# A change to a kernel

A Trainium2 kernel in raw Bass. Each change is traced through the code before it is run; then its result is given, and at the end why.

## The inputs

From the reference program:

~~~python
D_MODEL = 2048
BATCH = 1
SEQ = 256
DEPTH = 1
HEAD_DIM = 128
NSA_HEADS = 8
NSA_KV_HEADS = 2
NSA_GROUP = NSA_HEADS // NSA_KV_HEADS
CMP_BLOCK = 32
CMP_STRIDE = 16
SEL_BLOCK = 64
N_SEL = 16
WINDOW = 512
SEL_QUERY_BLOCK = 64
FORCE_BONUS = 1e4
DSA_HEADS = 8
KV_LATENT = 256
IDX_HEADS = 4
IDX_DIM = 64
DSA_TOPK_MAX = 256
QUERY_BLOCK = 128
GMLP_GROUPS = 8
GMLP_GROUP_DIM = 128
GMLP_WIDTH = GMLP_GROUPS * GMLP_GROUP_DIM
GMLP_CHUNK = 128
N_BRANCHES = 3
BRANCH_WIDTH = D_MODEL // 2
KV_COLS = NSA_KV_HEADS * HEAD_DIM
IN_SPLITS = (NSA_HEADS * HEAD_DIM,
             KV_COLS, KV_COLS,
             KV_COLS, KV_COLS,
             KV_COLS, KV_COLS,
             NSA_HEADS * 3,
             DSA_HEADS * HEAD_DIM,
             KV_LATENT,
             IDX_HEADS * IDX_DIM,
             IDX_DIM,
             IDX_HEADS,
             2 * GMLP_WIDTH,
             N_BRANCHES * D_MODEL)
IN_COLS = sum(IN_SPLITS)
N_GROUPS = 4
EXPERTS_PER_GROUP = 4
~~~

The reference program's inputs, by name, type and shape:

~~~text
x: float32 [1, 256, 2048]
w_in: float32 [1, 2048, 12380]
cmp_w1: float32 [1, 2, 4096, 128]
cmp_w2: float32 [1, 2, 128, 128]
cmp_pe: float32 [1, 2, 32, 128]
w_uk: float32 [1, 8, 256, 128]
w_uv: float32 [1, 8, 256, 128]
kv_norm_g: float32 [1, 256]
gmlp_ln_g: float32 [1, 1024]
gmlp_ln_b: float32 [1, 1024]
gmlp_w_s: float32 [1, 8, 128, 128]
gmlp_b_s: float32 [1, 8, 128]
w_branch: float32 [1, 3, 1024, 2048]
w_out: float32 [1, 2048, 2048]
ln1_g: float32 [1, 2048]
ln1_b: float32 [1, 2048]
router_group_w: float32 [1, 2048, 4]
router_group_b: float32 [1, 4]
router_expert_w: float32 [1, 2048, 16]
router_expert_b: float32 [1, 16]
expert_w_gate: float32 [1, 16, 2048, 512]
expert_w_up: float32 [1, 16, 2048, 512]
expert_w_down: float32 [1, 16, 512, 2048]
ln2_g: float32 [1, 2048]
ln2_b: float32 [1, 2048]
~~~

## The kernel

This version passes the check below. Parts that the changes do not touch are left out, as marked.

~~~python
from contextlib import ExitStack, contextmanager
import numpy as np
import concourse.bass as bass
from concourse import mybir
F32, F32R, I32 = mybir.dt.float32, mybir.dt.float32r, mybir.dt.int32
ALU, ACT, AX = mybir.AluOpType, mybir.ActivationFunctionType, mybir.AxisListType
P = 128
D = 2048
S = 256
T = S // P
KT = D // P
HEADS, KV, HD = 8, 2, 128
GROUP = HEADS // KV
# ... lines 14 to 24 left out
SLOTS = 64
# ... lines 26 to 36 left out
C_QB, C_CKV, C_QI, C_KI, C_UV, C_GM = 2584, 3608, 3864, 4120, 4188, 6236
# ... lines 38 to 42 left out
UNIT = 2048
RAW, SPLIT = 6, 2
QUADS = KT // 4
class Chain:
    def __init__(self, eng, sem):
        self.eng, self.sem, self.n, self.off = eng, sem, 0, 0
    def link(self, ins):
        self.n += 1
        ins.then_inc(self.sem, 1)
        self.eng.wait_ge(self.sem, self.off + self.n)
# ... lines 53 to 61 left out
def build(nc, A, out):
    offset = [1152]
    made = {}
    def at(name, off, shape, dt=F32):
        return nc.alloc_sbuf_tensor_at(name, shape, dt, offset=off)
    def sb(name, shape, dt=F32):
        size = -(-int(np.prod(shape[1:])) * 4 // 32) * 32
        off = offset[0]
        offset[0] += size
        assert offset[0] <= 229344, (name, offset[0])
        made[name] = off
        return at(name, off, shape, dt)
    with ExitStack() as ctx:
        def sem(name):
            return ctx.enter_context(nc.semaphore(name))
        w_in = A["w_in"][0]
        units = []
        def chunk_units(c0):
            for q in range(QUADS):
                src = w_in[q * 512:(q + 1) * 512, c0:c0 + 512].rearrange("(k p) n -> p k n", p=P)
# ... lines 82 to 92 left out
        w1u = len(units)
        for j in range(2):
            for q in range(2):
                src = A["cmp_w1"][0, j, q * 2048:(q + 1) * 2048, :].rearrange("(l p) m -> p l m", p=P)
                units.append((src, 16, P))
# ... lines 98 to 105 left out
        chunk("u1", C_UV + 512)
        U0 = len(units)
        NCH = len(chunks)
# ... lines 109 to 114 stand in the diff
        raw = sb("raw", [P, RAW, UNIT])
        whi = sb("whi", [P, SPLIT, UNIT], F32R)
        wlo = sb("wlo", [P, SPLIT, UNIT], F32R)
        xhi = sb("xhi", [P, KT, S], F32R)
        xlo = sb("xlo", [P, KT, S], F32R)
        acc = sb("acc", [P, T, D])
        o1 = sb("o1", [P, 2, HEADS, S], F32R)
# ... lines 122 to 127 stand in the diff
        ident = sb("ident", [P, P])
        dist = sb("dist", [P, 3 * P])
        ddsa = sb("ddsa", [P, 3 * P])
        distc = sb("distc", [P, T, NC + 1])
        slopes = sb("slopes", [P, HEADS])
        rowok = sb("rowok", [P, 1])
        gall = sb("gall", [P, GROUP, 12])
        sm = sb("sm", [P, T, NSM])
        qst = sb("qst", [P, 2, S])
        sP = sb("sP", [P, 4, 3 * P])
        sC = sb("sC", [P, 2, T, CG])
        pT = sb("pT", [P, 4, 512])
        khT = sb("khT", [P, 2, S])
        vh = sb("vh", [P, 2, T, HD])
        wuk = sb("wuk", [P, 2, 2, HD])
        wuv = sb("wuv", [P, 2, 2, HD])
        sig = sb("sig", [P, T, 512])
# ... lines 145 to 215 left out
        before, ones = carve(1, "before", [P, P]), carve(1, "ones", [P, P])
# ... lines 217 to 228 left out
        gb, gbT = at("gb", made["cT"], [2 * QUADS, 512]), carve(1, "gbT", [P, 2 * KT])
        wrg, wre = at("wrg", made["ddsa"], [P, KT, NG]), at("wre", made["dist"], [P, KT, NE])
        nmr = carve(1, "nmr", [P, T])
        wc = carve(1, "wc", [P, 2])
        assert small[1] <= made["pT"] + 8192
        main = [ctx.enter_context(nc.psum_tensor(f"main{j}", [P, 2, 512], F32)) for j in range(2)]
        att = ctx.enter_context(nc.psum_tensor("att", [P, 4, 512], F32))
        def sems(names):
# ... lines 237 to 243 stand in the diff
        x_ps, x_hi, x_lo, consts, part_hi, part_lo = sems("x_ps x_hi x_lo consts part_hi part_lo")
        part_in = [sem(f"part_in{k}") for k in range(4)]
        gn_in, pe_in, pe_ps, pe_out, w2_in, kvg_in, late_in = sems("gn_in pe_in pe_ps pe_out w2_in kvg_in late_in")
# ... lines 247 to 251 left out
        q_st, s_ps, s_max, s_exp, s_scaled = sems("q_st s_ps s_max s_exp s_scaled")
        p_ps, p_out, o_ps, o_hi, att_free = sems("p_ps p_out o_ps o_hi att_free")
        uk_in = [sem(f"uk_in{j}") for j in range(4)]
# ... lines 255 to 263 left out
        mlanded = [sem(f"mlanded{j}") if shared[j] is None else landed[shared[j]] for j in range(NP)]
# ... lines 265 to 299 left out
        def first_units(sp, some):
            for r in some:
                if r < 4:
                    sp.wait_ge(unit_used, U1)
                elif r < 6:
                    sp.wait_ge(m_ps, 8)
                elif r < 6 + RAW:
                    sp.wait_ge(lo_done, U1 + 11 + r - 6)
                else:
                    sp.wait_ge(unit_used, U1 + 4 * QUADS - (1 if r < 8 + RAW else 0))
# ... lines 310 to 331 left out
        def moe_pe(pe, residual_T, route):
# ... lines 333 to 360 left out
            pe.matmul(main[1][:, 1, 0:T * NE], ones[:], flat, start=True, stop=True).then_inc(r_ps, 1)
# ... lines 362 to 369 left out
            def scatter(c, before):
                pe.wait_ge(y_lo, before * 4 + c + 1)
                for t in range(T):
# ... lines 373 to 377 left out
                    pe.matmul(main[1][:, n % 2, :], rows, ylo[:, c % 2, :], start=False, stop=True).then_inc(sc_ps, 1)
            def last_scatter(c, m):
                pe.wait_ge(y_out, 1 + c)
                for n in range(T * c, T * c + T):
                    t, cols = blocks[n]
# ... lines 383 to 386 left out
            def step(m, turns=None):
                fixed = m if turns is None else None
                def unit(r):
                    j, value = landed_value(r, fixed, turns)
                    return mraw[j], mlanded[j], value
                def gate_up(q):
                    pe.wait_ge(xg_out, 1 + q + m * 4)
                    for w in range(2):
                        for a in range(2):
                            _, landed_, value = unit(4 * q + 2 * w + a)
                            pe.wait_ge(landed_, value)
                        for kk in range(4):
                            k = 4 * q + kk
                            for a in range(2):
                                src = unit(4 * q + 2 * w + a)[0]
                                half = slice(a * SLOTS, (a + 1) * SLOTS)
# ... lines 403 to 438 left out
                if turns is not None and turns[0] == "last":
                    pe.wait_ge(ht_out, 2 + m * 2)
                    for c in range(4):
                        for a in range(2):
                            _, landed_, value = unit(4 * QUADS + 2 * c + a)
                            pe.wait_ge(landed_, value)
                        for f in range(DE // P):
                            for a in range(2):
                                src = unit(4 * QUADS + 2 * c + a)[0]
                                half = slice(a * SLOTS, (a + 1) * SLOTS)
# ... lines 449 to 455 left out
                for f in range(DE // P):
                    if f % 2 == 0:
                        pe.wait_ge(ht_out, 1 + f // 2 + m * 2)
                    for a in range(2):
                        _, landed_, value = unit(4 * QUADS + 2 * f + a)
                        pe.wait_ge(landed_, value)
                    for c in range(4):
                        for a in range(2):
                            src = unit(4 * QUADS + 2 * f + a)[0]
                            half = slice(a * SLOTS, (a + 1) * SLOTS)
# ... lines 466 to 478 left out
        def act_tail(act, copy_T):
            copy_T(2)
            act.wait_ge(lt_ps, 1)
            act.activation(lgT[:], att[:, 3, 0:S], ACT.Copy).then_inc(lt_out, 1)
            act.activation(warm[:, 0:1], rowok[:], ACT.Sqrt)
            for t in range(T):
                act.wait_ge(t_ps, 4 + t)
                act.activation(xT[:, :, t * P:(t + 1) * P], att[:, t, :].rearrange("p (k s) -> p k s", s=P),
                               ACT.Copy).then_inc(t_out, 1)
# ... lines 488 to 499 left out
            def pair_step(m, final):
# ... lines 501 to 510 left out
                for j in range(2):
                    cols = slice(j * 256, (j + 1) * 256)
# ... lines 513 to 543 left out
        def dve_moe(dve, ch):
# ... lines 545 to 626 left out
            def add(m, n, t, cols):
                dve.wait_ge(sc_ps, n + 1 + m * 8)
                dve.tensor_tensor(out_acc[:, t, cols], out_acc[:, t, cols], main[1][:, n % 2, :], ALU.add).then_inc(sc_free, 1)
            def gated(m):
                dve.wait_ge(wsl_out, 1 + m)
                for j in range(2):
                    cols = slice(j * 256, (j + 1) * 256)
# ... lines 634 to 644 left out
            def final_adds(m):
# ... lines 646 to 655 left out
                dve.tensor_scalar(bag[:, :, 1], bag[:, :, 1], EPS, None, ALU.add).then_inc(l2_var, 1)
            def start_sum():
# ... lines 658 to 660 left out
                for t in range(T):
                    for q in range(QUADS):
                        cols = slice(q * 512, (q + 1) * 512)
# ... lines 664 to 688 left out
            def second(n):
                t, cols = blocks[n]
                dve.wait_ge(centred, n + 1)
                dve.scalar_tensor_tensor(out_acc[:, t, cols], out_acc[:, t, cols], rstd[:, t:t + 1], l2b[:, cols], ALU.mult,
                                         ALU.add).then_inc(out_ok, 1)
# ... lines 694 to 702 left out
        def dve_tail(dve, link, lo_at, merged):
            def residual(c):
                if c == 0:
                    dve.wait_ge(xr_in, 64)
                if c < 3:
                    dve.wait_ge(unit_used, U1 + (c + 1) * QUADS)
                cols = slice(c * 512, (c + 1) * 512)
                for t in range(T):
                    if c == 3:
                        if t == 0:
                            dve.wait_ge(rt_ok, 1)
                        else:
                            dve.wait_ge(unit_used, U1 + 4 * QUADS)
# ... lines 716 to 730 left out
            for u in range(U1 + 2, U1 + 16):
# ... lines 732 to 736 left out
                if u == U1 + 12:
                    dve.wait_ge(gw_ok, 1)
                    dve.tensor_reduce(sums[:, 0, :], wr[:, :, 0:NG + NE].rearrange("p k n -> p n k"), AX.X, ALU.add)
                    dve.tensor_reduce(sums[:, 1, :], bw[:].rearrange("p k n -> p n k"), AX.X, ALU.add).then_inc(gs_ok, 1)
# ... lines 741 to 750 left out
            dve.tensor_scalar(bag[:, :, 1], bag[:, :, 1], EPS, None, ALU.add).then_inc(l1_var, 1)
# ... lines 752 to 762 left out
        def _(sp):
            def load_x(q):
                cols = slice(q * 512, (q + 1) * 512)
                sp.dma_start(xin[:, :, cols], A["x"][0].rearrange("(t p) d -> p t d", p=P)[:, :, cols]).then_inc(x_in[q], 16)
            def load(u, slot, src, k, n, turn=None):
                if turn is None:
                    if u >= RAW:
                        sp.wait_ge(lo_done, u - RAW + 1)
                else:
                    sp.wait_ge(lo_done, turn)
                width = src.shape[-1]
                sp.dma_start(view(raw, slot, k, n)[:, :, 0:width], src).then_inc(landed[slot], 16)
            load_x(0)
            for k in range(4):
                sp.dma_start(raw[:, 0, k * 512:(k + 1) * 512], w_in[k * P:(k + 1) * P, C_CKV:C_CKV + 512]).then_inc(part_in[k], 16)
# ... lines 778 to 788 left out
            for b, n in enumerate(BR):
                with sp.Fori(0, 4) as i:
                    for j in range(UB):
                        u = U0 + b * 4 * UB + j
                        if j < QUADS:
                            src = w_in[j * 512:(j + 1) * 512, bass.ds(C_GM + n * D + i * 512, 512)]
                        else:
                            q = j - QUADS
                            col = (i + 4) % 4 * 512
                            src = A["w_branch"][0, n, q * 512:(q + 1) * 512, bass.ds(col, 512)]
# ... lines 799 to 810 left out
            for c in range(4):
                for q in range(QUADS):
                    u = U1 + c * QUADS + q
                    if u == U1 + 4:
                        sp.wait_ge(unit_used, U1 - 2)
# ... lines 816 to 819 left out
                    src = A["w_out"][0, q * 512:(q + 1) * 512, c * 512:(c + 1) * 512]
                    load(u, u % RAW, src.rearrange("(k p) n -> p k n", p=P), 4, 512)
            moe_loads(sp)
            for n, (t, cols) in enumerate(blocks):
                sp.wait_ge(out_ok, n + 1)
                sp.dma_start(out[0, t * P:(t + 1) * P, cols], out_acc[:, t, cols]).then_inc(out_done, 16)
            sp.wait_ge(out_done, 16 * len(blocks))
        @block.gpsimd
        def _(pool):
# ... lines 829 to 843 left out
            for h in range(HEADS):
                pool.memset(slopes[:, h:h + 1], 2.0 ** (-8.0 * (h + 1) / HEADS)).then_inc(consts, 1)
# ... lines 846 to 859 left out
            for t in range(T):
                pool.wait_ge(v_nrm, t + 1)
                ch.link(pool.tensor_tensor(vt[:, t, :], vt[:, t, :], lng[:], ALU.mult))
                pool.tensor_tensor(vt[:, t, :], vt[:, t, :], lnb[:], ALU.add).then_inc(v_ok, 1)
            pool.wait_ge(step_free, 9)
# ... lines 865 to 883 left out
        def _(pe):
# ... lines 885 to 904 left out
            def tokens(o, k, t, bh, bl, start, stop, skip=False):
                cols = slice(t * P, (t + 1) * P)
                return mm3(o, xhi[:, k, cols], xlo[:, k, cols], bh, bl, start, stop, skip)
            def features(o, k, wh, wl, start, stop, skip=False):
# ... lines 909 to 914 stand in the diff
                    pe.wait_ge(chunk_out, c - 1)
                return main[c % 2], chunks[name][1]
            def feature_chunk(name, hook=None):
                ps, u0 = start_chunk(name)
                for q in range(QUADS):
                    u = u0 + q
                    unit_ready(u)
                    wh, wl = view(whi, u % SPLIT, 4, 512), view(wlo, u % SPLIT, 4, 512)
# ... lines 923 to 928 left out
                    ins.then_inc(unit_used, 1)
                    if hook:
                        hook(u)
            def mixed_chunk(name, f0, t0, hook=None):
                ps, u0 = start_chunk(name)
# ... lines 934 to 940 stand in the diff
                    for kk in range(4):
                        k = 4 * q + kk
                        if u == 0:
                            if kk % 2 == 0:
                                pe.wait_ge(x_lo, kk // 2 + 1)
                            if kk < 3:
# ... lines 947 to 952 stand in the diff
                                     k == 0 and m == 0, k == KT - 1, True)
                        for t in range(T):
                            ins = tokens(ps[:, 1, t * 256:(t + 1) * 256], k, t, wh[:, kk, t0:t0 + 256],
# ... lines 956 to 958 left out
                    ins.then_inc(unit_used, 1)
                    if hook:
                        hook(u)
            def token_chunk(name, hook=None):
                ps, u0 = start_chunk(name)
                for q in range(QUADS):
                    u = u0 + q
                    unit_ready(u)
                    wh, wl = view(whi, u % SPLIT, 4, 512), view(wlo, u % SPLIT, 4, 512)
# ... lines 968 to 971 left out
                    ins.then_inc(unit_used, 1)
# ... lines 973 to 982 left out
            ins.then_inc(unit_used, 1)
            def index_key(u):
                if u == chunks["kcvc"][1]:
                    pe.wait_ge(pe_in, 16)
                    pe.transpose(att[:, 2, 0:2 * CMP], pein[:], ident[0:2 * CMP, 0:2 * CMP]).then_inc(pe_ps, 1)
                    pe.wait_ge(chunk_out, 2)
# ... lines 989 to 1015 left out
                    ins.then_inc(c_ps, 1)
            mixed_chunk("slc", 0, 256, latent_T)
            for j, (xh, xl) in enumerate(((xpkh, xpkl), (xpvh, xpvl))):
# ... lines 1019 to 1027 stand in the diff
                                  wl[:, l:l + LB, :].rearrange("p l m -> p (l m)"), q == 0 and l == 0,
                                  q == 1 and l == 16 - LB)
                    ins.then_inc(unit_used, 1)
            def compress2(u):
# ... lines 1032 to 1068 left out
                                            vt[:, c, g * HD:(g + 1) * HD], wsT[:, g, :], start=True, stop=True,
                                            skip_group_check=True)
                    ins.then_inc(mix_ps, 1)
            feature_chunk("qb1", spatial)
# ... lines 1073 to 1079 stand in the diff
                        if nsa:
                            c0 = q * (CW + P)
                            pe.matmul(att[:, 2 * a, c0 + CW:c0 + CW + n], rows, ksT[:, a, 0:n], start=(q == 0), stop=True,
# ... lines 1083 to 1089 left out
            def transposes(n_done, nsa):
                pe.wait_ge(s_scaled, n_done)
                for a in range(2):
                    for s_ in range(2 if nsa else 1):
                        seg = 2 * a + s_ if nsa else a
# ... lines 1095 to 1099 left out
            def values(n_done, nsa):
                pe.wait_ge(p_out, n_done)
# ... lines 1102 to 1118 left out
            def latent_kv(i, n_done):
                for a in range(2):
                    pe.wait_ge(uk_in[2 * a], 16 * n_done)
                    pe.wait_ge(uk_in[2 * a + 1], 16 * n_done)
# ... lines 1123 to 1132 left out
            def merged(c):
                pe.wait_ge(step_free, 10 + c)
                for j in (2 * c, 2 * c + 1):
                    if j >= 4:
                        pe.wait_ge(m_lo, j - 3)
                    for kk in range(2):
                        for t in range(T):
                            k = 2 * j + kk
                            ins = pe.transpose(att[:, j % 4, (kk * T + t) * P:(kk * T + t + 1) * P],
                                               acc[:, t, k * P:(k + 1) * P], ident[:])
                    ins.then_inc(m_ps, 1)
            def step(b, i):
                ub, it = U0 + b * 4 * UB, 4 * b
                src = (o1, o2, o1)[b]
                g, y = NCH % 2, (NCH + 1) % 2
# ... lines 1148 to 1154 stand in the diff
                            pe.wait_ge(att_free, 9)
                    pe.wait_ge(lo_done, u + 1 + i * UB)
                    wh, wl = view(whi, u % SPLIT, 4, 512), view(wlo, u % SPLIT, 4, 512)
                    for kk in range(4):
                        for t in range(T):
                            if j < QUADS:
                                k = 4 * j + kk
                                ins = tokens(main[g][:, t, :], k, t, wh[:, kk, :], wl[:, kk, :], k == 0, k == KT - 1)
                            else:
                                k = 4 * (j - QUADS) + kk
                                cols = slice(t * P, (t + 1) * P)
                                ins = mm3(main[y][:, t, :], src[:, 0, k, cols], src[:, 1, k, cols],
                                          wh[:, kk, :], wl[:, kk, :], k == 0, k == HEADS - 1)
                    ins.then_inc(unit_used, 1)
# ... lines 1169 to 1204 left out
            def route(c):
                pe.wait_ge(t_out, c + 1)
                pe.wait_ge(gw_ok, 1)
                for kk in range(4):
                    ins = pe.matmul(att[kk * RC:(kk + 1) * RC, 3, 0:S], wr[:, 4 * c + kk, :], xT[:, kk, :], start=(c == 0),
# ... lines 1210 to 1216 stand in the diff
                    pe.wait_ge(out_free, c - 1)
                for q in range(QUADS):
                    u = U1 + c * QUADS + q
                    unit_ready(u)
                    if c == 0:
                        pe.wait_ge(m_lo, 2 * q + 2)
                    wh, wl = view(whi, u % SPLIT, 4, 512), view(wlo, u % SPLIT, 4, 512)
                    last_unit = u == U1 + 4 * QUADS - 1
                    for j in range(4 * T):
                        kk, t = (j % 4, j // 4) if last_unit else (j // T, j % T)
                        k = 4 * q + kk
                        cols = slice(t * P, (t + 1) * P)
                        ins = mm3(ps[:, t, :], mhi[:, k, cols], mlo[:, k, cols], wh[:, kk, :], wl[:, kk, :],
# ... lines 1230 to 1233 left out
                    ins.then_inc(unit_used, 1)
# ... lines 1235 to 1254 left out
        def _(act):
            act.dma_start(pein[:], A["cmp_pe"][0].rearrange("a l d -> (a l) d")).then_inc(pe_in, 16)
            def hi(u, slot, turn=None, n=UNIT, wait=None):
                turn = turn if turn is not None else u // RAW
                act.wait_ge(landed[slot], 16 * (turn + (1 if slot else 0)))
                if wait is not None:
                    act.wait_ge(unit_used, wait)
                act.activation(whi[:, u % SPLIT, 0:n], raw[:, slot, 0:n], ACT.Copy).then_inc(hi_done, 1)
# ... lines 1263 to 1268 stand in the diff
                act.wait_ge(unit_used, last(name) + 1)
                ps = main[c % 2]
                flat = lambda ap: ap.rearrange("p a b -> p (a b)")
                if name == "small":
                    act.activation(smT[0:NSM, :], ps[0:NSM, 0, 0:S], ACT.Copy).then_inc(chunk_out, 1)
                elif name == "ckv":
                    act.activation(flat(ctm[:]), ps[:, 1, :], ACT.Copy).then_inc(ach, 1)
                    act.activation(flat(qiT[:]), ps[:, 0, :], ACT.Copy).then_inc(chunk_out, 1)
                elif name == "kcvc":
                    act.activation(flat(kcT[:]), ps[:, 0, :], ACT.Copy)
                    act.activation(flat(vcT[:]), ps[:, 1, :], ACT.Copy).then_inc(chunk_out, 1)
                elif name in ("slc", "win"):
                    k_, v_ = (ksT[:], vs) if name == "slc" else (kwx[:, :, CW:], vw)
                    act.activation(k_, ps[:, 0, :].rearrange("p (a s) -> p a s", a=KV), ACT.Copy)
                    act.activation(flat(v_[:]), ps[:, 1, :], ACT.Copy).then_inc(chunk_out, 1)
                elif name[0] == "q":
                    dst = qaT if name[1] == "a" else qbT
                    for j in range(2):
                        h = int(name[2]) * 4 + j * 2
                        ins = act.activation(flat(dst[:, h:h + 2, :]), ps[:, j, :], ACT.Copy, scale=HD ** -0.5)
                    ins.then_inc(chunk_out, 1)
                elif name[0] == "v":
                    for t in range(T):
                        ins = act.activation(vt[:, t, int(name[1]) * 512:(int(name[1]) + 1) * 512], ps[:, t, :],
                                             ACT.Gelu_apprx_tanh)
                    ins.then_inc(chunk_out, 1)
                else:
# ... lines 1296 to 1302 stand in the diff
                    after[last(name) + 2] = (lambda name=name: evacuate(name))
            def extra(u):
                if u == 7:
                    act.wait_ge(pe_ps, 1)
                    act.activation(peT[:], att[:, 2, 0:2 * CMP], ACT.Copy).then_inc(pe_out, 1)
# ... lines 1308 to 1318 left out
                if u == 12:
                    for j, (a, b) in enumerate(((xpk, xpkh), (xpv, xpvh))):
                        act.wait_ge(xp_sum, j + 1)
                        act.activation(b[:], a[:], ACT.Copy).then_inc(xp_hi, 1)
                if u == last("slc") + 3:
                    act.wait_ge(c_ps, 1)
                    act.activation(cT[:].rearrange("p c s -> p (c s)"), att[:, 2, :], ACT.Copy).then_inc(c_out, 1)
                if u == w1u + 5:
                    act.wait_ge(unit_used, w1u + 4)
# ... lines 1328 to 1342 left out
                if u == last("win") + 2:
                    act.wait_ge(cc_ps, 1)
                    act.activation(kwx[:, :, 0:NC], att[:, 3, 0:KV * NC].rearrange("p (a n) -> p a n", a=KV),
                                   ACT.Copy).then_inc(cc_out, 1)
# ... lines 1347 to 1350 left out
                if u == last("win") + 3:
                    for j in range(2):
                        act.wait_ge(ws_ps, j + 1)
                        act.activation(wsT[:, 4 * j:4 * j + 4, :].rearrange("p g t -> p (g t)"), att[:, j, :],
                                       ACT.Copy).then_inc(ws_out, 1)
# ... lines 1356 to 1358 left out
            def x_part(j):
                act.wait_ge(x_ps, j + 1)
                act.activation(xhi[:, 2 * j:2 * j + 2, :].rearrange("p k s -> p (k s)"),
                               att[:, j % 4, :], ACT.Copy).then_inc(x_hi, 1)
            def first_part(k):
# ... lines 1364 to 1369 stand in the diff
            for k in range(1, 4):
                first_part(k)
            x_part(2)
            x_part(3)
            for u in range(1, U0):
# ... lines 1375 to 1380 left out
                    act.dma_start(kvg[:], A["kv_norm_g"].to_broadcast([P, LAT])).then_inc(kvg_in, 16)
                    act.dma_start(ws[:], A["gmlp_w_s"][0].rearrange("g t s -> t g s")).then_inc(ws_in, 16)
                if u in after:
# ... lines 1384 to 1389 stand in the diff
            act.activation(o1[:, 0].rearrange("p h s -> p (h s)"), mixt[:].rearrange("p g s -> p (g s)"),
                           ACT.Copy).then_inc(oc_hi, 1)
            def exps(i, n_done, nsa):
                act.wait_ge(s_max, n_done)
                for a in range(2):
                    for s_ in range(2 if nsa else 1):
                        seg = 2 * a + s_ if nsa else a
# ... lines 1397 to 1400 left out
                        if nsa:
# ... lines 1402 to 1405 left out
            def merged(c):
                for j in (2 * c, 2 * c + 1):
                    act.wait_ge(m_ps, j + 1)
# ... lines 1409 to 1419 stand in the diff
                        act.dma_start(wuv[:, a], A["w_uv"][0, bass.ds(4 * a + i, 1)].rearrange("a (c p) d -> p (a c) d", p=P)).then_inc(uk_in[2 * a + 1], 16)
                for j in range(UB):
                    u = U0 + b * 4 * UB + j + 2
                    hi(u, u % RAW, turn=u // RAW + i * (UB // RAW), wait=u - 1 + i * UB)
                    if b == 0:
                        if j == 1:
                            exps(i, 1 + i, True)
                        if j == 3:
                            act.wait_ge(p_ps, 1 + i)
                            act.activation(pT[:, :, 0:3 * P], att[:, :, 0:3 * P], ACT.Copy)
                            act.activation(pT[:, 0, 3 * P:4 * P], att[:, 0, 3 * P:4 * P], ACT.Copy).then_inc(p_out, 1)
                    if b == 1:
                        if j == 0:
                            act.wait_ge(kv_ps, 1 + i)
                            act.activation(khT[:].rearrange("p a s -> p (a s)"), att[:, 2, :], ACT.Copy).then_inc(kh_out, 1)
                        if j == 1:
                            exps(i, 5 + i, False)
                        if j == 3:
                            act.wait_ge(p_ps, 5 + i)
                            act.activation(pT[:, 0:2, 0:3 * P], att[:, 0:2, 0:3 * P], ACT.Copy).then_inc(p_out, 1)
                    if b < 2 and j == 4:
                        act.wait_ge(o_ps, 4 * b + 1 + i)
                        for a in range(2):
# ... lines 1443 to 1448 stand in the diff
                            ins = act.activation(sig[:, t, :], main[NCH % 2][:, t, :], ACT.Sigmoid)
                        ins.then_inc(chunk_out, 1)
                    if b == 2 and isinstance(i, int) and 1 <= j < 4:
# ... lines 1452 to 1456 left out
            def copy_T(c):
                act.wait_ge(t_ps, c + 1)
                act.activation(xT[:].rearrange("p k s -> p (k s)"), att[:, 0:2, :].rearrange("p a s -> p (a s)"),
                               ACT.Copy).then_inc(t_out, 1)
            for u in range(U1 + 2, U1 + 16):
# ... lines 1462 to 1466 left out
                if u == U1 + QUADS + 3:
                    act.wait_ge(gb_ps, 1)
                    act.activation(gbT[:].rearrange("p (a q k) -> p a q k", a=2, k=4),
                                   att[:, 2, 0:2 * KT].rearrange("p (k a q) -> p a q k", k=4, a=2),
                                   ACT.Copy).then_inc(gb_out, 1)
            act_tail(act, copy_T)
        @block.vector
        def _(dve):
            ch = Chain(dve, dch)
            link = ch.link
            def lo(u, slot, value, n=UNIT):
                dve.wait_ge(hi_done, value)
# ... lines 1479 to 1484 stand in the diff
            def top_rounds(n):
                for _ in range(n):
                    for q in range(T):
                        link(dve.max(top8[:, q, :], qseg(score, q)))
                        link(dve.match_replace(qseg(score, q), top8[:, q, :], qseg(score, q), TAKEN))
            def extra(u):
# ... lines 1491 to 1509 left out
                if u == 8:
                    dve.wait_ge(c_ssq, 2)
                    dve.tensor_scalar(ssq[:], ssq[:], 1.0 / LAT, EPS, ALU.mult, ALU.add).then_inc(c_var, 1)
# ... lines 1513 to 1532 left out
                if u == 11:
                    dve.wait_ge(chunk_out, 3)
# ... lines 1535 to 1543 left out
                if u == 13:
                    for j, (a, b, c) in enumerate(((xpk, xpkh, xpkl), (xpv, xpvh, xpvl))):
                        dve.wait_ge(xp_hi, j + 1)
                        dve.tensor_tensor(c[:], a[:], b[:].bitcast(F32), ALU.subtract).then_inc(xp_lo, 1)
# ... lines 1548 to 1555 left out
                if u == last("v1") + 3:
                    dve.wait_ge(chunk_out, chunks["v1"][0] + 1)
# ... lines 1558 to 1564 left out
                    dve.tensor_scalar(bag[:, :, 1], bag[:, :, 1], EPS, None, ALU.add).then_inc(v_var, 1)
# ... lines 1566 to 1580 left out
                if u == last("u0") + 3:
                    dve.wait_ge(att_free, 1)
                    dve.wait_ge(chunk_out, chunks["u0"][0] + 1)
                    dve.tensor_tensor(mixt[:, 0:4, :], mixt[:, 0:4, :], uT[:, 0:4, :], ALU.mult).then_inc(mix_u, 1)
            def x_part(j):
                dve.wait_ge(x_hi, j + 1)
                dst = (slice(None), slice(2 * j, 2 * j + 2))
                dve.tensor_tensor(xlo[dst].rearrange("p k s -> p (k s)"), att[:, j % 4, :],
                                  xhi[dst].rearrange("p k s -> p (k s)").bitcast(F32), ALU.subtract).then_inc(x_lo, 1)
            def first_part(k):
                if k < 3:
                    dve.wait_ge(part_hi, k + 1)
                else:
                    dve.wait_ge(hi_done, 1)
                cols = slice(k * 512, (k + 1) * 512)
                ins = dve.tensor_tensor(wlo[:, 0, cols], raw[:, 0, cols], whi[:, 0, cols].bitcast(F32), ALU.subtract)
                ins.then_inc(part_lo if k < 3 else lo_done, 1)
# ... lines 1598 to 1604 left out
            for u in range(1, U0):
                lo_at(u)
                if u < 3:
                    x_part(2 * u + 2)
# ... lines 1609 to 1615 stand in the diff
            dve.tensor_tensor(o1[:, 1].rearrange("p h s -> p (h s)"), mixt[:].rearrange("p g s -> p (g s)"),
                              o1[:, 0].rearrange("p h s -> p (h s)").bitcast(F32), ALU.subtract).then_inc(step_free, 1)
            def softmax_in(i, n_done, nsa):
                dve.wait_ge(s_ps, n_done)
                dd = dist if nsa else ddsa
                for a in range(2):
                    sl = slopes[:, bass.ds(4 * a + i, 1)]
                    for q in range(T):
                        if nsa:
# ... lines 1625 to 1641 left out
            def softmax_out(i, n_done, nsa):
                dve.wait_ge(s_exp, n_done)
# ... lines 1644 to 1649 left out
                for a in range(2):
                    for s_ in range(2 if nsa else 1):
                        seg = 2 * a + s_ if nsa else a
# ... lines 1653 to 1656 left out
                        if nsa:
# ... lines 1658 to 1660 left out
            def merged(c):
                for j in (2 * c, 2 * c + 1):
                    dve.wait_ge(m_hi, j + 1)
                    dst = (slice(None), slice(2 * j, 2 * j + 2))
# ... lines 1665 to 1672 stand in the diff
                            softmax_in(i, 1 + i, True)
                        if j == 1:
                            softmax_out(i, 1 + i, True)
# ... lines 1676 to 1682 left out
                    if b < 2 and j == 4:
                        dve.wait_ge(o_hi, 4 * b + 1 + i)
                        dst = (o2, o1)[b]
                        for a in range(2):
# ... lines 1687 to 1702 stand in the diff
                with ch.loop(4 if b < 2 else 3, (3, 3, 1)[b]) as i:
                    step(b, i)
            step(2, 3)
# ... lines 1706 to 1725 left out
~~~

## The check

Each version is built for the chip and then run in the instruction-level simulator with its race detector on. The run must end, and the outputs must be finite and agree with the reference within bounds. A version can fail by a data race, a semaphore race, a deadlock, NaN or inf, wrong values, a read of memory that it has not written, or a refusal by the build. The simulator fills memory that was never written with NaN and refuses most reads of bytes that still belong to an earlier tile.

## Change 1, to the kernel above

~~~diff
--- before.py
+++ after.py
@@ -109,6 +109,7 @@
         UB = QUADS + 2
         BR = [2, 0, 1]
         U1 = U0 + NB * 4 * UB
+        HALVED = [1, *range(w1u, w1u + 5)]
         assert UB % RAW == 0 and UB % SPLIT == 0
         def last(name):
             return chunks[name][1] + (QUADS - 1 if name != "small" else 0)
@@ -122,6 +123,8 @@
         o2 = sb("o2", [P, 2, HEADS, S], F32R)
         qaT = sb("qaT", [P, HEADS, S])
         qbT = sb("qbT", [P, HEADS, S])
+        qall = at("qall", made["qaT"], [P, 2 * HEADS, S])
+        assert made["qbT"] == made["qaT"] + 8192
         ksT, kwx = sb("ksT", [P, KV, S]), sb("kwx", [P, KV, CW + S])
         vs, vw = sb("vs", [P, T, KV * HD]), sb("vw", [P, T, KV * HD])
         cT = sb("cT", [P, LAT // P, S])
@@ -237,7 +240,7 @@
             return (sem(n) for n in names.split())
         landed = [sem(f"landed{j}") for j in range(RAW)]
         hi_done, lo_done, unit_used = sems("hi_done lo_done unit_used")
-        chunk_out = sem("chunk_out")
+        chunk_out, u1_out = sem("chunk_out"), sem("u1_out")
         step_free = sem("step_free")
         pch, ach, dch = sems("pch ach dch")
         x_in = [sem(f"x_in{q}") for q in range(QUADS)]
@@ -909,6 +912,11 @@
                 return mm3(o, wh, wl, xhi[:, k, :], xlo[:, k, :], start, stop, skip)
             def unit_ready(u):
                 pe.wait_ge(lo_done, u + 1)
+            def half_ready(u, half):
+                if half == 0 and u in HALVED:
+                    pe.wait_ge(part_lo, 4 + HALVED.index(u))
+                else:
+                    unit_ready(u)
             def start_chunk(name):
                 c = chunks[name][0]
                 if c >= 2:
@@ -934,7 +942,7 @@
                 for q in range(QUADS):
                     u = u0 + q
                     if u:
-                        unit_ready(u)
+                        half_ready(u, 0)
                     if u and name == "ckv":
                         pe.wait_ge(x_lo, 2 * q + 2)
                     wh, wl = view(whi, u % SPLIT, 4, 512), view(wlo, u % SPLIT, 4, 512)
@@ -947,6 +955,8 @@
                                 pe.wait_ge(part_lo, kk + 1)
                             else:
                                 unit_ready(0)
+                        if kk == 2 and u in HALVED:
+                            half_ready(u, 1)
                         for m in range(2):
                             c = f0 + m * P
                             features(ps[:, 0, m * S:(m + 1) * S], k, wh[:, kk, c:c + P], wl[:, kk, c:c + P],
@@ -1019,9 +1029,10 @@
                 pe.wait_ge(xp_lo, j + 1)
                 for q in range(2):
                     u = w1u + 2 * j + q
-                    unit_ready(u)
                     wh, wl = view(whi, u % SPLIT, 16, P), view(wlo, u % SPLIT, 16, P)
                     for l in range(0, 16, LB):
+                        if l % 8 == 0:
+                            half_ready(u, l // 8)
                         cols = slice((q * 16 + l) * KV * NC, (q * 16 + l + LB) * KV * NC)
                         ins = mm3(att[0:LB * KV * NC, 3 - 2 * j, :], xh[:, cols], xl[:, cols],
                                   wh[:, l:l + LB, :].rearrange("p l m -> p (l m)"),
@@ -1073,7 +1084,7 @@
             feature_chunk("u0")
             feature_chunk("u1")
             def scores(n_done, nsa):
-                pe.wait_ge(q_st, n_done)
+                pe.wait_ge(q_st, n_done + (0 if nsa else 1))
                 for a in range(2):
                     for q in range(T):
                         n, rows = (q + 1) * P, qst[:, a, q * P:(q + 1) * P]
@@ -1148,7 +1159,7 @@
                 for j in range(UB):
                     u = ub + j
                     if j == 0:
-                        pe.wait_ge(chunk_out, NCH + it + i)
+                        pe.wait_ge(chunk_out, NCH - 1 + it + i)
                     if j == QUADS:
                         pe.wait_ge(step_free, 1 + it + i)
                         if b == 2:
@@ -1210,7 +1221,7 @@
                                     stop=(c == 2), skip_group_check=True)
                 if c == 2:
                     ins.then_inc(lt_ps, 1)
-            pe.wait_ge(chunk_out, NCH + 12)
+            pe.wait_ge(chunk_out, NCH + 11)
             for c in range(4):
                 ps = main[(NCH + c) % 2]
                 if c >= 2:
@@ -1263,6 +1274,13 @@
             def hi_at(u):
                 if u == SMALL:
                     act.wait_ge(gn_in, 16)
+                if u in HALVED:
+                    act.wait_ge(landed[u % RAW], 16 * (u // RAW + 1))
+                    if u >= SPLIT:
+                        act.wait_ge(unit_used, u - SPLIT + 1)
+                    for cols, done in ((slice(0, UNIT // 2), part_hi), (slice(UNIT // 2, UNIT), hi_done)):
+                        act.activation(whi[:, u % SPLIT, cols], raw[:, u % RAW, cols], ACT.Copy).then_inc(done, 1)
+                    return
                 hi(u, u % RAW, n=(KT * NSM if u == SMALL else UNIT), wait=u - SPLIT + 1 if u >= SPLIT else None)
             def evacuate(name):
                 c, u0 = chunks[name]
@@ -1296,7 +1314,7 @@
                     for j in range(2):
                         g = int(name[1]) * 4 + j * 2
                         ins = act.activation(flat(uT[:, g:g + 2, :]), ps[:, j, :], ACT.Gelu_apprx_tanh)
-                    ins.then_inc(chunk_out, 1)
+                    ins.then_inc(u1_out if name == "u1" else chunk_out, 1)
             after = {}
             for name in chunks:
                 if name != "u1":
@@ -1364,6 +1382,12 @@
                 act.wait_ge(part_in[k], 16)
                 ins = act.activation(whi[:, 0, k * 512:(k + 1) * 512], raw[:, 0, k * 512:(k + 1) * 512], ACT.Copy)
                 ins.then_inc(part_hi if k < 3 else hi_done, 1)
+            def queries(h):
+                for a in range(2):
+                    src = qall[:, GROUP * a + h, :] if isinstance(h, int) else \
+                        qall[:, bass.ds(h + GROUP * a, 1), :].rearrange("p a s -> p (a s)")
+                    ins = act.activation(qst[:, a, :], src, ACT.Copy)
+                ins.then_inc(q_st, 1)
             x_part(0)
             first_part(0)
             x_part(1)
@@ -1384,6 +1408,7 @@
                     after[u]()
                 extra(u)
             hi_at(U0)
+            queries(0)
             evacuate("u1")
             hi_at(U0 + 1)
             act.wait_ge(mix_u, 2)
@@ -1409,11 +1434,8 @@
                     act.activation(mhi[:, 2 * j:2 * j + 2, :].rearrange("p k s -> p (k s)"), att[:, j % 4, :],
                                    ACT.Copy).then_inc(m_hi, 1)
             def step(b, i):
-                if b < 2:
-                    for a in range(2):
-                        ins = act.activation(qst[:, a, :], (qaT, qbT)[b][:, bass.ds(4 * a + i, 1), :].rearrange("p a s -> p (a s)"),
-                                             ACT.Copy)
-                    ins.then_inc(q_st, 1)
+                if b == 1:
+                    queries(2 * GROUP + i)
                 if b == 1:
                     for a in range(2):
                         act.dma_start(wuk[:, a], A["w_uk"][0, bass.ds(4 * a + i, 1)].rearrange("a (c p) d -> p (a c) d", p=P)).then_inc(uk_in[2 * a], 16)
@@ -1443,6 +1465,8 @@
                             ins = act.activation((o2, o1)[b][:, 0, bass.ds(4 * a + i, 1), :].rearrange("p a s -> p (a s)"),
                                                  att[:, a, 0:S], ACT.Copy)
                         ins.then_inc(o_hi, 1)
+                    if b == 0 and j == 4:
+                        queries(i + 1)
                     if j == 3:
                         act.wait_ge(step_free, 4 * b + 1 + i)
                         for t in range(T):
@@ -1479,6 +1503,13 @@
                 dve.tensor_tensor(wlo[:, u % SPLIT, 0:n], raw[:, slot, 0:n], whi[:, u % SPLIT, 0:n].bitcast(F32),
                                   ALU.subtract).then_inc(lo_done, 1)
             def lo_at(u):
+                if u in HALVED:
+                    for cols, made_, value, done in ((slice(0, UNIT // 2), part_hi, 4 + HALVED.index(u), part_lo),
+                                                     (slice(UNIT // 2, UNIT), hi_done, u + 1, lo_done)):
+                        dve.wait_ge(made_, value)
+                        dve.tensor_tensor(wlo[:, u % SPLIT, cols], raw[:, u % RAW, cols], whi[:, u % SPLIT, cols].bitcast(F32),
+                                          ALU.subtract).then_inc(done, 1)
+                    return
                 lo(u, u % RAW, u + 1, KT * NSM if u == SMALL else UNIT)
             def qseg(tensor, q):
                 return tensor[:, P:3 * P] if q else tensor[:, 0:P]
@@ -1609,7 +1640,7 @@
                     x_part(2 * u + 3)
                 extra(u)
             lo_at(U0)
-            dve.wait_ge(chunk_out, NCH)
+            dve.wait_ge(u1_out, 1)
             dve.tensor_tensor(mixt[:, 4:8, :], mixt[:, 4:8, :], uT[:, 4:8, :], ALU.mult).then_inc(mix_u, 1)
             lo_at(U0 + 1)
             dve.wait_ge(oc_hi, 1)
@@ -1665,8 +1696,20 @@
                     dve.tensor_tensor(mlo[dst].rearrange("p k s -> p (k s)"), att[:, j % 4, :],
                                       mhi[dst].rearrange("p k s -> p (k s)").bitcast(F32), ALU.subtract).then_inc(m_lo, 1)
             def step(b, i):
+                def update(u):
+                    dve.wait_ge(chunk_out, NCH + 4 * b + i)
+                    dve.wait_ge(unit_used, u - 1 + i * UB)
+                    a_ = acc[:, :, bass.ds(i * 512, 512)]
+                    y = main[(NCH + 1) % 2]
+                    if b == 0:
+                        dve.tensor_tensor(a_, sig[:], y[:], ALU.mult).then_inc(step_free, 1)
+                    else:
+                        link(dve.tensor_tensor(sig[:], sig[:], y[:], ALU.mult))
+                        dve.tensor_tensor(a_, a_, sig[:], ALU.add).then_inc(step_free, 1)
                 for j in range(UB):
                     u = U0 + b * 4 * UB + j + 2
+                    if j == 5 and isinstance(i, int):
+                        update(u)
                     lo(u, u % RAW, u + 1 + i * UB)
                     if b == 0:
                         if j == 0:
@@ -1687,16 +1730,8 @@
                             ins = dve.tensor_tensor(dst[:, 1, bass.ds(4 * a + i, 1), :].rearrange("p a s -> p (a s)"), att[:, a, 0:S],
                                                     dst[:, 0, bass.ds(4 * a + i, 1), :].rearrange("p a s -> p (a s)").bitcast(F32), ALU.subtract)
                         ins.then_inc(att_free, 1)
-                    if j == 5:
-                        dve.wait_ge(chunk_out, NCH + 1 + 4 * b + i)
-                        dve.wait_ge(unit_used, u - 1 + i * UB)
-                        a_ = acc[:, :, bass.ds(i * 512, 512)]
-                        y = main[(NCH + 1) % 2]
-                        if b == 0:
-                            dve.tensor_tensor(a_, sig[:], y[:], ALU.mult).then_inc(step_free, 1)
-                        else:
-                            link(dve.tensor_tensor(sig[:], sig[:], y[:], ALU.mult))
-                            dve.tensor_tensor(a_, a_, sig[:], ALU.add).then_inc(step_free, 1)
+                    if j == 5 and not isinstance(i, int):
+                        update(u)
                     if b == 2 and isinstance(i, int) and 1 <= j < 4:
                         merged(j - 1)
             for b in range(NB):
~~~

### Trace

1. Hunks in order.
- `HALVED`: unit list, 1 and `w1u..w1u+4`.
- `qall`: alias over `qaT` and `qbT`, 16 heads.
- `u1_out`: one new semaphore.
- `half_ready`, `mixed_chunk`, the cmp_w1 loop: PE waits on `part_lo` for half 0 and on `lo_done` for half 1.
- `scores`: `q_st` wait is one higher for `nsa` false.
- PE `step` and output phase: `chunk_out` waits one lower.
- ACT `hi_at`: two half copies, `part_hi` then `hi_done`.
- `evacuate("u1")`: increments `u1_out`.
- `queries`: writes `qst`, increments `q_st`. It is called before `evacuate("u1")`, at b=0 j=4, and at the start of each b=1 step.
- DVE `lo_at`: two halves. The prefix waits on `u1_out`. `update` moves ahead of `lo` for integer `i` only.

2. Unit numbers. `index_key` waits `chunk_out` 2 at the first kcvc unit, so ckv and small precede it: ckv 0..3, small 4, kcvc 5..8. ACT's `u == 7` and DVE's `u == 11` with `chunk_out` 3 fit. slc is 9..12, so `w1u` = 13 and `HALVED` = [1, 13, 14, 15, 16, 17].

3. Does the new `landed` wait fit every slot? `hi` waits `16 * (turn + (1 if slot else 0))`, since unit 0 lands on `part_in`. The new line always uses `u // RAW + 1`. Slots of the halved units are 1, 1, 2, 3, 4, 5, never 0. Unit 13 waits `landed[1]` 48, from units 1, 7 and 13. Unit 17 waits `landed[5]` 48, from 5, 11 and 17. The list stops just before unit 18, where the formula would overcount.

4. Half counts. `first_part` gives `part_hi` = 3 and `hi_done` = 1. Unit 1 makes `part_hi` 4 and `hi_done` 2; DVE waits 4+0 = 4, then u+1 = 2. Unit 13 makes `part_hi` 5, `hi_done` 14; unit 17 makes 9 and 18. `part_lo` follows the same numbers, and PE waits `4 + HALVED.index(u)`, at most 9. Each semaphore has one incrementing engine in the printed lines, and the Trainium skill calls those queues strict FIFO, so no other increment can meet a wait.

5. Do the halves cover what PE reads? Half 0 is elements 0..1023. In a 4x512 view that is kk 0 and 1; the second wait stands at `kk == 2`. In a 16x128 view it is l 0..7. `LB` spans one 512-column matmul, so it is 4: l runs 0, 4, 8, 12, with waits at 0 and 8. If unit 17 were read by a feature or token chunk instead, `unit_ready` would still cover all of it.

6. Could a half overwrite a live slot? Unit 13 uses `whi` slot 1, last read by unit 11. ACT waits `unit_used` 12, meaning units 0..11 are done. DVE writes `wlo` after `part_hi`, hence after that wait. Unit 1 is the first user of slot 1. The reload of raw slot 1 (unit 7) waits `lo_done` 2, raised by the second half, issued after the first on the same FIFO engine; ACT's raw reads precede both through `part_hi` and `hi_done`.

7. `chunk_out` renumbering. Chunks other than u1 give NCH-1. Each of 12 steps adds one at the sigmoid.
- Step b=0 i=0: PE waits NCH-1, so u0 is evacuated. u0 has index NCH-2, the parity of `main[NCH % 2]`, which is the group the step writes first.
- i=1 waits NCH, the first sigmoid. b=2 i=3 waits NCH+10. The output phase waits NCH+11, the total.
- DVE `update` waits NCH+4b+i: NCH for the first, NCH+11 for the last.

8. Can PE overwrite u1's banks, now that it no longer waits for u1? `y` is u1's `main[(NCH+1) % 2]`. At `j == QUADS` PE waits `step_free` 1. That comes from DVE's `o1[:, 1]` subtract, after `oc_hi`, which ACT issues after `mix_u` 2; the second `mix_u` follows `u1_out` 1. The evacuation is therefore finished.

9. `q_st` and operands. `queries(0)` gives 1. b=0 j=4 of i=0..3 copies h=1..4 and gives 2..5. The h=4 copy takes qall heads 4 and 8, inside 16; head 8 is `qbT` head 0, already written, and no scores use the copy. b=1 copies heads 8+i and 12+i and gives 6..9. PE waits 1+i for nsa and (5+i)+1 = 6+i otherwise. Every count matches its data. The alias is exact: 8*256*4 = 8192 bytes, asserted. Expressions such as `8 + i` in `bass.ds` have printed counterparts. SBUF-to-SBUF ACT copies are legal.

10. WAR on `qst`. At b=0 j=4, `act.wait_ge(o_ps, 4 * b + 1 + i)` precedes `queries(i + 1)`. `o_ps` comes from the value matmuls, which need `p_out`, hence this step's scores; matmuls complete in order. In b=1 the previous step's same wait precedes the copy. The throwaway copy has no reader.

11. RAW on `qaT` at `queries(0)`. `hi_at(U0)` waits `unit_used` U0-1, a u1 unit, and PE entered u1 only after `chunk_out` NCH-2. That covers every chunk before u0, all q chunks included; ACT has thus waited on completion of those writes.

12. The early `q_st` 1 lets step 0's scores write `att` sooner. Is the spatial result still there? `q_st` used to follow `mix_u` 2. Now PE's own path must order it: unit U0-1 needs `lo_done` U0, and DVE does `lo_at(U0-1)` only after `extra(U0-2)`, where `last("u0") + 3` waits `att_free` 1. PE has passed that before any step begins. The lines raising `att_free` 1 are left out, but DVE's next use is `mixt`, not `att`.

13. Is `qst` shared with a prefix buffer? It is written earlier than before, with u1 not yet evacuated. `uT`, `vt`, `mixt` and the carve area are placed in left-out lines; no printed line puts anything over `made["qst"]`. This stays open and unassigned.

14. Moved `update`. Only `step(2, 3)` has integer `i`. There u + 18 is U1+1, and the update waits `unit_used` U1. The last branch unit U1-1 got its `lo` at j=3, and its `step_free` 12 wait is met by 1+11. Nothing needs `lo(U1+1)` first, so no cycle forms. `merged` runs at j 1..3, before it. The final `step_free` is 13, which PE's `merged(3)` waits for. In loops the order is unchanged.

15. Prefix cycle check. ACT `queries(0)` waits on nothing new; `evacuate("u1")` waits `unit_used` U0, reachable because `lo_at(U0-1)` precedes DVE's `u1_out` wait. One semaphore is added; the total is not printable.

16. Weighing. Counts, halves and buffer reuse all close. The riskiest new access is the early `qst` write with the earlier `att` scores; the `o_ps` wait and the `att_free` 1 wait ahead of `lo_at(U0-1)` close the printed part, leaving only hidden placement of `qst`. The forecast is a pass.

Verdict before the run: it passes the check (chance of passing: 83 in 100).

### Result

The version read memory that it had not written, or went out of bounds.

~~~text
RuntimeError: Attempt to read data for sbuf tensor qall_59 (id: 16) accessed memory that's potentially conflicting with
  - qaT_57 (line 66, 
~~~

## Trying a fix

The message, cut after "line 66,", refuses a read through `qall` (`qall_59`, id 16) of bytes that conflict with `qaT_57`. Line 66 is the allocating `return` in `at`. `evacuate` writes chunk results through `dst = qaT if name[1] == "a" else qbT`, while `queries(0)` is the first reader and goes through the new handle `qall`, which nothing has written. Equal addresses do not make the bytes belong to that handle; the line `qall = at(...)` set this off. A repair has to write and read the queries through one handle. Reading `qaT` and `qbT` would split the loop's `queries(i + 1)`, whose last turn reads heads 4 and 8, so the writes in `evacuate` move instead. `qbT` has the same slip and moves with `qaT`; no other printed line uses either handle.

~~~diff
--- before.py
+++ after.py
@@ -1301,8 +1301,7 @@
                     act.activation(flat(v_[:]), ps[:, 1, :], ACT.Copy).then_inc(chunk_out, 1)
                 elif name[0] == "q":
-                    dst = qaT if name[1] == "a" else qbT
                     for j in range(2):
-                        h = int(name[2]) * 4 + j * 2
-                        ins = act.activation(flat(dst[:, h:h + 2, :]), ps[:, j, :], ACT.Copy, scale=HD ** -0.5)
+                        h = (0 if name[1] == "a" else HEADS) + int(name[2]) * 4 + j * 2
+                        ins = act.activation(flat(qall[:, h:h + 2, :]), ps[:, j, :], ACT.Copy, scale=HD ** -0.5)
                     ins.then_inc(chunk_out, 1)
                 elif name[0] == "v":
~~~

Both query tensors are now written through `qall`: heads 0 to 7 for the qa chunks, 8 to 15 for qb, the same bytes as before. Every read in `queries` then meets its own handle, and no count or space total changes. The remaining risk is left-out code that uses `qaT` or `qbT` or lays a buffer over them, and the early write of `qst`, whose placement step 13 left open. A pass is likely. Chance of passing: 83 in 100.

The patched version failed with a data race.

~~~text
RaceCondition: Single-core race (core 0)
WRITE(qst_73) without proper synchronization with prior op WRITE(qst_73) which is Activation instruction #230, but this WRITE is only synchronized with Activation instructions through #224.
Prior Instruction I-7011 : ACT Activation out=[dt.float32@qst_73_set:[[512, 128], [1, 256]]] in=[dt.float32@qall_59_set:R[Activation_tmp_7009][[4096, 128], [1, 256]], 0, 1, 0] func=ActivationFunctionType.Copy 
Current Instruction I-7041 : ACT Activation out=[dt.float32@qst_73_set:[[512, 128], [1, 256]]] in=[dt.float32@qall_59_set:R[Activation_tmp_7039][[4096, 128], [1, 256]], 0, 1, 0] func=ActivationFunctionType.Copy 
~~~

### A second try, on top of the first

The refused read through `qall` is gone; a fault that it hid shows. Activation instruction I-7011 wrote `qst`, and I-7041 writes it again while ordered only after Activation instructions through #224, short of #230. Both read `qall` at a register offset. At b=0, i=3, `queries(i + 1)` makes a fifth copy, raising `q_st` to 5, after the `o_ps` wait. No `scores` reads it, so no PE count proves it complete before `queries(2 * GROUP + i)` writes again. That throwaway copy, from `if b == 0 and j == 4`, set it off; the other copies are read by `scores`, and `o_ps` then orders them. ACT must wait for completion itself: before the b=1 copy `q_st` stands at 5 + i. Waiting there keeps the early copies and every PE count.

~~~diff
--- before.py
+++ after.py
@@ -1435,4 +1435,5 @@
             def step(b, i):
                 if b == 1:
+                    act.wait_ge(q_st, 5 + i)
                     queries(2 * GROUP + i)
                 if b == 1:
~~~

Five increments precede b=1: one from the prefix and four from b=0. Each b=1 step adds one after its wait, so 5 + i is always reached, and no uncounted increment is ordered before the wait. The last copy's increment also covers its partner, as single increments do elsewhere. No deadlock can come from ACT's own earlier work. A further race later in the run, in `update` or the output phase, remains possible but less likely. Chance of passing: 88 in 100.

The patched version passed the check.

The run confirms the shared handle and the completion wait together; the patched version was not run on a chip. The wait cures the write race. The `evacuate` hunk satisfies the checker with the same data at the same addresses. ACT now waits for the throwaway copy to complete before it issues the first b=1 copy; in later b=1 steps `o_ps` already orders the copies. Skipping the `queries(4)` copy would be another mend, but it would also remove one `q_st` increment, so the PE wait in `scores` would have to go back to `n_done`, or it would never be met in the first b=1 step.

## Why change 1 failed

Most reads through one tensor are refused while the bytes belong to another; this comes from the stated check and the first message. Before the change, each query was written and read through one handle. The second rule comes from the second message: an Activation write needs order after the previous write of its bytes, also when that is Activation's own. A reader normally supplied it.

Only the checker objects to the `qall` read: addresses are equal, and step 11's order holds. The chip was not run.

The trace in hindsight. Step 9 stopped short: "The alias is exact: 8*256*4 = 8192 bytes, asserted." That is true of the address, but the step never asked under which name the bytes had been written. Step 11 left the same gap: its order is right, but order was all that it checked, and step 13 looked for hidden overlaps on `qst` while the declared overlap was printed.

Step 10 was also incomplete. "The throwaway copy has no reader" covers reads only. It does not ask what orders that write to `qst` against the next one, at the start of b=1. The second run reported a race between two such writes, and the patched version passed with a wait between them.

The recounts of `chunk_out`, `q_st`, `part_hi` and `part_lo` hold. Step 16 was false where it said that buffer reuse closes, "leaving only hidden placement of `qst`". It looked at the early `qst` write and the earlier `att` scores; the faults lay in the name read by that copy and in the later unread copy.

To carry over. When a change lays a second tensor over existing ones with `alloc_sbuf_tensor_at`, check which name last wrote the bytes before each read through the new name; under this checker, equal addresses and correct waits are not enough. When a copy has no reader, check also what orders it before the next write of its bytes.
